# A change to a kernel

A Trainium2 kernel in Tile for eight cores. Each change is traced through the code before it is run; then its result is given, and at the end why.

## The inputs

From the reference program:

~~~python
D_MODEL = 1024
BATCH = 1
SEQ = 128
DEPTH = 1
DEC_BATCH = 1
DEC_SEQ = 512
PAST_LEN = 128
GRID_W = 64
N_DIFF_HEADS = 4
DIFF_HEAD_DIM = 64
ATT_WIDTH = N_DIFF_HEADS * 2 * DIFF_HEAD_DIM
N_FOURIER_GROUPS = 4
FOURIER_GROUP_DIM = 128
FOURIER_WIDTH = N_FOURIER_GROUPS * FOURIER_GROUP_DIM
MIX_WIDTH = ATT_WIDTH + FOURIER_WIDTH
IN_WIDTH = 3 * ATT_WIDTH + FOURIER_WIDTH
ROPE_BASE = 10000.0
Q_BLOCK = 128
N_PEER_HEADS = 8
PEER_KEY_DIM = 256
N_KEYS = 128
N_EXPERTS = N_KEYS * N_KEYS
PEER_TOPK = 16
TOKEN_BLOCK = 128
EPS = 1e-6
kernel_name = "hybrid_diffattn_fnet_peer_dit_step"
_drawn_inputs = setup_float32
def setup_float32(seed: int = 0) -> dict:
    key = jax.random.key(0)
    ks = jax.random.split(key, 24)
    f32 = jnp.float32
    nrm = lambda k, shp, sc: jax.random.normal(k, shp, f32) * sc
    D = D_MODEL
    cshape = (DEC_BATCH, DEPTH, PAST_LEN, N_DIFF_HEADS, 2 * DIFF_HEAD_DIM)
    return {
        "x_prompt": nrm(ks[0], (BATCH, SEQ, D), 1.0),
        "x_sample": nrm(ks[1], (DEC_BATCH, DEC_SEQ, D), 1.0),
        "cache_k": nrm(ks[2], cshape, 1.0),
        "cache_v": nrm(ks[3], cshape, 1.0),
        "c": nrm(ks[4], (DEC_BATCH, D), 1.0),
        "c_ctx": nrm(ks[5], (D,), 1.0),
        "w_mod": nrm(ks[6], (DEPTH, D, 6 * D), D ** -0.5),
        "b_mod": nrm(ks[7], (DEPTH, 6 * D), 0.01),
        "norm1_g": 1.0 + nrm(ks[8], (DEPTH, D), 0.05),
        "w_in": nrm(ks[9], (DEPTH, D, IN_WIDTH), D ** -0.5),
        "lam_q1": nrm(ks[10], (DEPTH, DIFF_HEAD_DIM), 0.1),
        "lam_k1": nrm(ks[11], (DEPTH, DIFF_HEAD_DIM), 0.1),
        "lam_q2": nrm(ks[12], (DEPTH, DIFF_HEAD_DIM), 0.1),
        "lam_k2": nrm(ks[13], (DEPTH, DIFF_HEAD_DIM), 0.1),
        "subln_g": 1.0 + nrm(ks[14], (DEPTH, 2 * DIFF_HEAD_DIM), 0.05),
        "w_fourier": nrm(ks[15], (DEPTH, N_FOURIER_GROUPS, FOURIER_GROUP_DIM, FOURIER_GROUP_DIM), FOURIER_GROUP_DIM ** -0.5),
        "w_out": nrm(ks[16], (DEPTH, MIX_WIDTH, D), MIX_WIDTH ** -0.5),
        "norm2_g": 1.0 + nrm(ks[17], (DEPTH, D), 0.05),
        "w_query": nrm(ks[18], (DEPTH, D, N_PEER_HEADS * PEER_KEY_DIM), D ** -0.5),
        "sub_keys": nrm(ks[19], (DEPTH, N_PEER_HEADS, 2, N_KEYS, PEER_KEY_DIM // 2), (PEER_KEY_DIM // 2) ** -0.5),
        "expert_u": nrm(ks[20], (DEPTH, N_EXPERTS, D), D ** -0.5),
        "expert_v": nrm(ks[21], (DEPTH, N_EXPERTS, D), 0.5),
        "final_g": 1.0 + nrm(ks[22], (D,), 0.05),
    }
def setup_float32(seed=0):
    import zlib
    import numpy as np
    out = dict(_drawn_inputs(seed))
    spreads = {}
    factors = {'lam_q1': 5.712}
    for name, (base, spread) in spreads.items():
        noise = np.random.default_rng([zlib.crc32(name.encode()), seed]).standard_normal(out[name].shape)
        drawn = base * np.exp(spread * noise) if base else spread * noise
        out[name] = __import__('jax').numpy.asarray(drawn.astype(out[name].dtype))
    for name, factor in factors.items():
        out[name] = (out[name] * factor).astype(out[name].dtype)
    return out
def setup_inputs():
    return {k: jnp.asarray(v).astype(jnp.bfloat16) for k, v in setup_float32(0).items()}
~~~

## The kernel

This version passes the check below. Parts that the changes do not touch are left out, as marked.

~~~python
import numpy as np
import concourse.bass as bass
from concourse import mybir
from concourse.kernels.custom_comms.mesh import tile_mesh_einops_device
BF = mybir.dt.bfloat16
F32 = mybir.dt.float32
I32 = mybir.dt.int32
U16 = mybir.dt.uint16
A = mybir.AluOpType
ACT = mybir.ActivationFunctionType
AX = mybir.AxisListType
ALL = [list(range(8))]
EPS = 1e-6
LAM_INIT = 0.2
CORE8 = ("core_a", "core_b", "hbm")
CORE4 = ("core_a", "core_b")
def input_shard_spec():
    return {
        "w_mod": (None, None, CORE8),
        "b_mod": (None, CORE8),
# ... lines 21 to 26 stand in the diff
def _bf(a):
    import ml_dtypes
    return np.ascontiguousarray(np.asarray(a, np.float64).astype(np.float32).astype(ml_dtypes.bfloat16))
def _tables():
    nf = 16
    inv = 10000.0 ** (-np.arange(nf) / nf)
    tok = np.arange(512)
    ar = (tok // 64)[:, None] * inv
    ac = (tok % 64)[:, None] * inv
    ang = np.concatenate([ar, ar, ac, ac], axis=-1)
# ... lines 37 to 58 left out
def kernel(tc, ins, outs):
# ... lines 60 to 65 left out
    d_ones = nc.inline_tensor(ones_np, name="c_ones")
    d_x1 = [nc.dram_tensor(f"x1_rows{i}", [80, 512], F32) for i in range(2)]
    V, S, G, T, SP = nc.vector, nc.scalar, nc.gpsimd, nc.tensor, nc.sync
    ET = mybir.EngineType
    def act(out, in_, func, **k):
        return S.activation(out, in_, func, **k)
    def gate(dma, after):
        tc.add_manual_dep(dma.ins, after.ins.name, mybir.DependencyInfo(mybir.DependencyClass.Sync, mybir.DependencyReason.DATA), reason="order loads behind an exchange")
    import contextlib
    es = contextlib.ExitStack()
    with es:
        pers = es.enter_context(tc.sbuf_pool(name="pers", bufs=1))
        psA = es.enter_context(tc.psum_pool(name="psA", bufs=2))
        psB = es.enter_context(tc.psum_pool(name="psB", bufs=4))
        es.enter_context(tc.manual_schedule(engines={ET.PE, ET.Activation, ET.DVE, ET.SP}))
        def big(name):
            return psA.tile([128, 2, 512], F32, name=name, tag="big")
        def small(shape, dt, name):
# ... lines 84 to 96 stand in the diff
        ones4 = pers.tile([64, 64], F32, name="ones4")
        x1 = pers.tile([80, 1024], F32, name="x1")
# ... lines 99 to 107 stand in the diff
            V.tensor_scalar(tmp, ss, 1.0 / n, EPS, op0=A.mult, op1=A.add)
            G.tensor_tensor(out, tmp, nhalf[0:out.shape[0], :], op=A.pow)
        with tc.sbuf_pool(name="front", bufs=1) as fr, tc.sbuf_pool(name="fr2", bufs=2) as fr2:
            f0cm = tc.sbuf_pool(name="f0", bufs=1)
            f0 = f0cm.__enter__()
            cc = f0.tile([128, 2, 8], BF, name="cc")
            wm = f0.tile([128, 8, 768], BF, name="wm")
            wmv = ins["w_mod"][0].rearrange("(p j) c -> p j c", j=8)
            def load_wm(q):
                SP.dma_start(out=wm[:, :, 256 * q:256 * q + 256], in_=wmv[:, :, 256 * q:256 * q + 256])
            load_wm(0)
            S.dma_start(out=cc[:, 0, :], in_=ins["c_ctx"][:].rearrange("(p j) -> p j", j=8))
            S.dma_start(out=cc[:, 1, :], in_=ins["c"][0].rearrange("(p j) -> p j", j=8))
# ... lines 121 to 126 left out
            S.dma_start(out=cst[:], in_=d_const[:, :])
# ... lines 128 to 132 left out
            G.dma_start(out=vecb[:], in_=ins["b_mod"][0].rearrange("(a p) -> a p", p=128))
            G.dma_start(out=vec[0:8, :], in_=ins["norm1_g"][0].rearrange("(a p) -> a p", p=128))
            G.dma_start(out=vec[8:16, :], in_=ins["norm2_g"][0].rearrange("(a p) -> a p", p=128))
            G.dma_start(out=vec[16:17, :], in_=ins["subln_g"][:, :])
            G.dma_start(out=vec[17:25, :], in_=ins["final_g"][:].rearrange("(a p) -> a p", p=128))
            lq = fr.tile([1, 4, 64], BF, name="lq")
            for i, n in enumerate(("lam_q1", "lam_k1", "lam_q2", "lam_k2")):
                G.dma_start(out=lq[:, i, :], in_=ins[n][0:1, :])
            one1 = fr.tile([1, 128], F32, name="one1")
            V.memset(one1[:], 1.0)
            xt = f0.tile([128, 5, 1024], BF, name="xt")
            xs = ins["x_sample"][0]
            xp = ins["x_prompt"][0]
            xsm = xs[bass.ds(sh * 256, 256), :].rearrange("(a p) d -> p a d", p=128)
            xso = xs[bass.ds(oh * 256, 256), :].rearrange("(a p) d -> p a d", p=128)
            SP.dma_start(out=xt[:, 0, :], in_=xsm[:, 0])
            SP.dma_start(out=xt[:, 1, :], in_=xsm[:, 1])
            SP.dma_start(out=xt[0:64, 4, :], in_=xp[bass.ds(sh * 64, 64), :])
            SP.dma_start(out=xt[64:128, 4, :], in_=xp[bass.ds(oh * 64, 64), :])
            SP.dma_start(out=xt[:, 2, :], in_=xso[:, 0])
            SP.dma_start(out=xt[:, 3, :], in_=xso[:, 1])
            wi = fr.tile([128, 8, 4, 128], BF, name="wi")
            wiv = ins["w_in"][0].rearrange("(a p) (f h c) -> p a f h c", p=128, f=4, h=4)
            wi_dma = []
            for f in (1, 0, 2, 3):
                wi_dma.append(SP.dma_start(out=wi[:, :, f, :], in_=wiv[:, :, f, bass.ds(hh, 1), :].rearrange("p a h c -> p a (h c)")))
            rp = fr.tile([128, 2, 512], BF, name="rp")
            rpv = d_rope[:, :, :].rearrange("k p t -> p k t")
            SP.dma_start(out=rp[:, :, 0:256], in_=rpv[:, :, bass.ds(sh * 256, 256)])
            SP.dma_start(out=rp[:, :, 256:512], in_=rpv[:, :, bass.ds(oh * 256, 256)])
            ck = fr.tile([128, 128], BF, name="ck")
            cv = fr.tile([128, 128], BF, name="cv")
            SP.dma_start(out=ck[:], in_=ins["cache_k"][0, 0, :, 0, :])
            SP.dma_start(out=cv[:], in_=ins["cache_v"][0, 0, :, 0, :])
            wf = fr.tile([128, 128], BF, name="wf")
            SP.dma_start(out=wf[:], in_=ins["w_fourier"][0, 0])
            DT = fr.tile([128, 4, 2, 256], BF, name="DT")
            SP.dma_start(out=DT[:, 0:2], in_=d_dft[bass.ds(sh, 1), bass.ds(sh * 256, 256)].rearrange("o (a p) k t -> p (o a) (k t)", p=128))
            SP.dma_start(out=DT[:, 2:4], in_=d_dft[bass.ds(sh, 1), bass.ds(oh * 256, 256)].rearrange("o (a p) k t -> p (o a) (k t)", p=128))
            DP = fr.tile([128, 2, 64], BF, name="DP")
# ... lines 173 to 186 stand in the diff
            th = f0.tile([128, 2, 8], F32, name="th")
            act(th[:], cc[:], ACT.Tanh, scale=0.5)
            V.tensor_scalar(th[:], th[:], 0.5, 0.5, op0=A.mult, op1=A.add)
            sf = f0.tile([128, 2, 8], F32, name="sf")
            V.tensor_tensor(sf[:], th[:], cc[:], op=A.mult)
            sc = f0.tile([128, 8, 4], BF, name="sc")
            scv = sc[:].rearrange("p j c -> p c j")
            V.tensor_copy(scv[:, 0:2], sf[:])
            V.tensor_tensor(scv[:, 2:4], sf[:], scv[:, 0:2], op=A.subtract)
            xT = fr.tile([128, 8, 768], BF, name="xT")
            ss = fr.tile([128, 5], F32, name="ss")
            rs = fr.tile([128, 5], F32, name="rs")
            rt = fr.tile([128, 5], F32, name="rt")
# ... lines 200 to 207 left out
            def norm_b(t):
                xn = f0.tile([128, 1024], BF, name="xn", bufs=2)
                V.tensor_scalar(xn[:], xt[:, t, :], rs[:, t:t + 1], None, op0=A.mult)
                pt = small([128, 8, 128], BF, "pxt")
                for d in range(8):
                    T.transpose(pt[:, d, :], xn[:, d * 128:(d + 1) * 128], ident)
                XN[t] = pt
            def norm_c(t, eng=None):
                a, b = cols[t]
                (S.copy if eng is S else V.tensor_copy)(xT[:, :, a:b], XN[t][:])
            pvb = small([128, 6], BF, "pvb")
            T.transpose(pvb[:], vecb[:], cst[0:6, 0:6])
            V.tensor_copy(vecT[:, 25:31], pvb[:])
            def warm_pe(n, width=512):
                pwm = big("pwm")
                for _ in range(n):
                    T.matmul(pwm[:, 0, 0:width], ident, cst[:, 0:width], start=True, stop=True)
            warm_pe(2)
            pm = small([128, 6, 4], F32, "pmod")
            for ct in range(6):
                if ct in (2, 4):
                    warm_pe(4 if ct == 2 else 1)
# ... lines 230 to 233 left out
            V.tensor_tensor(mc3, pm[:, :, 0:2], vecT[:, 25:31].unsqueeze(2).broadcast_to([128, 6, 2]), op=A.add)
            mdone = V.tensor_tensor(mc3, pm[:, :, 2:4], mc3, op=A.add)
            tile_mesh_einops_device(tc, modall[:].rearrange("p (r a) c -> p r (a c)", r=8), modc[:], repeat="R p f -> S p R f", replica_groups=ALL)
            gate(wi_dma[0], mdone)
            pv_ = small([128, 25], BF, "pvec")
            T.transpose(pv_[:], vec[:], cst[0:25, 0:25])
            V.tensor_copy(vecT[:, 0:25], pv_[:])
            warm_pe(4)
            A1 = fr.tile([128, 8, 2], F32, name="A1")
            hT = xT
            def modulate(d, lo, hi, c, eng):
                o = hT[:, d, lo:hi]
                if eng is S:
                    act(o, o, ACT.Identity, scale=A1[:, d, c:c + 1], bias=modall[:, d, c:c + 1])
                else:
                    eng.tensor_scalar(o, o, A1[:, d, c:c + 1], modall[:, d, c:c + 1], op0=A.mult, op1=A.add)
            lj = fr.tile([1, 2, 64], F32, name="lj")
            ld = fr.tile([1, 2], F32, name="ld")
# ... lines 252 to 256 left out
            warm_pe(2, 256)
            norm_r(1)
            norm_b(1)
            warm_pe(2, 256)
# ... lines 261 to 263 left out
            warm_pe(2, 256)
            norm_r(2)
            norm_c(1)
            V.tensor_scalar(A1[:], modall[:, 8:16, :], 1.0, None, op0=A.add)
            V.tensor_tensor(A1[:], A1[:], vecT[:, 0:8].unsqueeze(2).broadcast_to([128, 8, 2]), op=A.mult)
# ... lines 269 to 272 left out
            for d in range(8):
                modulate(d, 0, 256, 1, S if d % 2 else V)
                modulate(d, 256, 384, 0, G if d % 2 else (S if d % 4 else V))
            kT = fr.tile([128, 768], BF, name="kT")
            pkA = big("pkA")
            pkB = big("pkB")
            pq = small([128, 320], F32, "pq")
            for d in range(8):
                T.matmul(pkA[:, 0, 0:384], wi[:, d, 1, :], hT[:, d, 0:384], start=(d == 0), stop=(d == 7))
            norm_c(2, S)
# ... lines 283 to 285 left out
            kraw = fr.tile([128, 2, 256], BF, name="kraw")
            qT = fr.tile([128, 320], BF, name="qT")
            qraw = fr.tile([128, 256], BF, name="qraw")
            modulate(0, 384, 640, 1, V)
            modulate(1, 384, 640, 1, S)
# ... lines 291 to 293 left out
            S.copy(kraw[:, 0, :], pkA[:, 0, 0:256])
# ... lines 295 to 298 left out
            S.copy(kT[:, 384:512], pkA[:, 0, 256:384])
            V.tensor_scalar(qT[:, 256:320], pq[:, 256:320], 0.125, None, op0=A.mult)
            vfs = fr.tile([128, 5, 256], BF, name="vfs")
            kvp = fr.tile([64, 256], BF, name="kvp")
            wi3 = wi[:].rearrange("p a f c -> p a (f c)")
            PVF = {}
            def vf(t):
                a, b = cols[t]
                lo = 256 if t < 4 else 128
                pvf = small([128, 512], F32, "pvf")
# ... lines 309 to 311 left out
            def vfc(t):
                S.copy(vfs[:, t, :], PVF[t][:, 256:512])
                if t == 4:
                    S.copy(kvp[:], PVF[t][0:64, 128:384])
            PU = {}
            def utile(a, eng):
                if a not in PU:
                    pu = PU[a] = small([128, 8, 128], BF, "pu")
                    for d in range(8):
                        T.transpose(pu[:, d, :], UN[a][:, d * 128:(d + 1) * 128], ident)
                if eng is None:
                    return
                pu = PU[a]
                return (V.tensor_copy if eng == "v" else S.copy)(UT[:, :, a * 128:a * 128 + 128], pu[:])
            sb = fr.tile([128, 8, 2, 40], BF, name="sb")
# ... lines 327 to 331 left out
            for i in range(3):
                MX[i] = fr.tile([128, 2], F32, name=f"mx{i}")
                ZZ[i] = fr.tile([128, 2], F32, name=f"zz{i}")
                RR[i] = fr.tile([128, 2], F32, name=f"rr{i}")
                SO[i] = fr.tile([128, 1], F32, name=f"so{i}")
                RO[i] = fr.tile([128, 1], F32, name=f"ro{i}")
                TM[i] = fr.tile([128, 1], F32, name=f"tm{i}")
            def scores(i, m):
                r = slice(64 * m, 64 * m + 64)
                if i == 2:
                    p = small([128, 128], F32, "psp")
                    T.matmul(p[0:64, :], qT[r, 256:320], kT[r, 384:512], start=True, stop=True)
                    PS[i, m, "v"] = p[0:64, :]
                else:
                    p = big("ps")
# ... lines 347 to 364 left out
            def sw(i):
                n, k = NQ[i], NK[i]
                V.reciprocal(RR[i][0:n, 1:2], ZZ[i][0:n, 1:2])
                V.tensor_scalar(RR[i][0:n, 0:1], ZZ[i][0:n, 0:1], lam[0:n, :], RR[i][0:n, 1:2], op0=A.mult, op1=A.mult)
                G.tensor_scalar(RR[i][0:n, 1:2], ZZ[i][0:n, 0:1], ZZ[i][0:n, 0:1], EPS, op0=A.mult, op1=A.mult)
                e0, e1 = EE[i, 0][0:n, 0:k], EE[i, 1][0:n, 0:k]
                return V.scalar_tensor_tensor(e1, e1, RR[i][0:n, 0:1], e0, op0=A.mult, op1=A.add)
            def sT(i, eng="s"):
                n, k = NQ[i], NK[i]
                nb = k // 128
                pw = small([128, 5, 128], BF, "pw")
                for b in range(nb):
                    T.transpose(pw[:, b, 0:n], EE[i, 1][0:n, b * 128:(b + 1) * 128], cst[0:n, 0:n])
                wT = fr2.tile([128, 5, 128], BF, name="wT")
                (V.tensor_copy if eng == "v" else S.copy)(wT[:, 0:nb, 0:n], pw[:, 0:nb, 0:n])
                WT[i] = wT
            def spv(i):
                n, nb = NQ[i], NK[i] // 128
                po = small([128, 128], F32, "po")
# ... lines 384 to 389 left out
            def snorm_a(i):
                n = NQ[i]
                V.tensor_scalar(TM[i][0:n, :], SO[i][0:n, :], 1.0 / 128, RR[i][0:n, 1:2], op0=A.mult, op1=A.add)
                G.tensor_tensor(RO[i][0:n, :], TM[i][0:n, :], nhalf[0:n, :], op=A.pow)
            def snorm_b(i):
                n = NQ[i]
                V.tensor_scalar(AN[i][0:n, :], PO[i][0:n, :], RO[i][0:n, :], 1.0 - LAM_INIT, op0=A.mult, op1=A.mult)
            def sout(i):
                n = NQ[i]
                pa = small([128, 128], BF, "pa")
                T.transpose(pa[:, 0:n], AN[i][0:n, :], cst[0:n, 0:n])
                o = sb[:, :, 0, 16 * i:16 * i + 16] if i < 2 else sb[:, :, 0, 32:40]
                return V.tensor_scalar(o, pa[:, 0:n].rearrange("p (r i) -> p r i", r=8), vecT[:, 16:17], None, op0=A.mult)
            PR = {}
            def rope_a(raw, tag):
                pr = PR[tag] = small([128, 256], F32, "prr")
                T.matmul(pr[:], rotm, raw, start=True, stop=True)
            def rope(dst, raw, cs, tag):
# ... lines 408 to 410 left out
                ta = fr.tile([128, 256], BF, name=f"ta{tag}")
                tb = fr.tile([128, 256], BF, name=f"tb{tag}")
                V.tensor_tensor(ta[:], raw, rp[:, 0, cs], op=A.mult)
                V.tensor_tensor(tb[:], pr[:], rp[:, 1, cs], op=A.mult)
                V.tensor_tensor(dst, ta[:], tb[:], op=A.add)
            f0cm.__exit__(None, None, None)
            f1cm = tc.sbuf_pool(name="f1", bufs=1, reuse_waits="tile")
            f1 = f1cm.__enter__()
            wo = f1.tile([128, 8, 1024], BF, name="wo")
            wov = ins["w_out"][0].rearrange("(a p) c -> p a c", p=128)
            for a in range(0, 8, 2):
                SP.dma_start(out=wo[:, a:a + 2, :], in_=wov[:, a:a + 2, :])
            for s_ in range(2):
# ... lines 424 to 429 stand in the diff
            rope(kT[:, 128:384], kraw[:, 0, :], slice(0, 256), 1)
            for d in range(8):
                T.matmul(pkB[:, 1, 0:256], wi[:, d, 1, :], hT[:, d, 384:640], start=(d == 0), stop=(d == 7))
            vf(0)
            S.copy(kraw[:, 1, :], pkB[:, 1, 0:256])
            rope_a(kraw[:, 1, :], 2)
            V.tensor_tensor(lj[:], lqv[:, :, 0, :], lqv[:, :, 1, :], op=A.mult)
            V.tensor_reduce(ld[:], lj[:], axis=AX.X, op=A.add)
            pck = small([128, 128], BF, "pck")
            T.transpose(pck[:], ck[:], ident)
            S.copy(kT[:, 0:128], pck[:])
# ... lines 441 to 452 left out
            V.tensor_scalar(ld[:, 0:1], ld[:, 1:2], ld[:, 0:1], LAM_INIT, op0=A.subtract, op1=A.subtract)
            sexp(0, 0)
            smax(0, 1)
            vf(1)
            pcd = small([128, 256], F32, "pcd")
            T.matmul(pcd[:, 0:128], cdm, wf[:], start=True, stop=True)
# ... lines 459 to 468 stand in the diff
            smax(1, 0)
            sexp(1, 0)
            scores(1, 1)
            smax(1, 1)
            sexp(1, 1)
            sT(2)
# ... lines 475 to 486 left out
            pf = big("pf")
# ... lines 488 to 491 left out
            S.copy(fc[:, 0:512], pf[:, 0, :])
# ... lines 493 to 500 left out
            pfot = big("pfo")
            pfo = pfot[:, 0, 0:320]
            T.matmul(pfo[:, 0:256], cdw[:, 0, :], fc[:, 0:256], start=True, stop=False)
            T.matmul(pfo[:, 0:256], cdw[:, 1, :], fc[:, 256:512], start=False, stop=True)
            T.matmul(pfo[:, 256:320], cdw[:, 0, :], fc[:, 512:576], start=True, stop=False)
            T.matmul(pfo[:, 256:320], cdw[:, 1, :], fc[:, 576:640], start=False, stop=True)
            for b in range(2):
                S.copy(sb[:, :, 1, 16 * b:16 * b + 16], pfo[:, 128 * b:128 * b + 128].rearrange("p (r i) -> p r i", r=8))
            S.copy(sb[:, :, 1, 32:40], pfo[:, 256:320].rearrange("p (r i) -> p r i", r=8))
# ... lines 510 to 521 stand in the diff
            g1row = f1.tile([80, 1024], BF, name="g1row")
            gex = f1.tile([128, 8, 80], BF, name="gex")
            gex2 = pers.tile([128, 2, 3, 2, 16, 2], BF, name="gex2")
            A2 = f1.tile([128, 8, 2], F32, name="A2")
            A2e = f1.tile([128, 8, 80], F32, name="A2e")
            B2e = f1.tile([128, 8, 80], F32, name="B2e")
            def expand(dst, src):
                gate(G.tensor_copy(dst[:, :, 0:64], src[:, :, 1:2].broadcast_to([128, 8, 64])), salast)
                gate(G.tensor_copy(dst[:, :, 64:80], src[:, :, 0:1].broadcast_to([128, 8, 16])), salast)
            expand(gex[:], modall[:, 16:24, :])
            gate(G.tensor_scalar(A2[:], modall[:, 32:40, :], 1.0, None, op0=A.add), salast)
            G.tensor_tensor(A2[:], A2[:], vecT[:, 8:16].unsqueeze(2).broadcast_to([128, 8, 2]), op=A.mult)
            expand(A2e[:], A2[:])
            expand(B2e[:], modall[:, 24:32, :])
            for b in range(2):
# ... lines 537 to 550 stand in the diff
            mvp = mixT[:, :, 64:80].rearrange("p (k h) (s t) -> p k h s t", k=2, s=2)
            for k in range(2):
                mcopy = V.tensor_copy(mvs[:, k], rvv[:, :, :, k, 0:32])
                V.tensor_copy(mvp[:, k], rvv[:, :, :, k, 32:40])
            ss2 = f1.tile([80, 4], F32, name="ss2")
            rs2 = f1.tile([80, 1], F32, name="rs2")
            tm2 = f1.tile([80, 1], F32, name="tm2")
            jk2 = f1.tile([80, 512], BF, name="jk2")
            for k, (lo, hi) in enumerate(((0, 320), (320, 640), (640, 896), (896, 1024))):
                pot = small([128, 512], F32, "po1")
                po = pot[0:80, 0:hi - lo]
                for kt in range(8):
                    T.matmul(po, mixT[:, kt, :], wo[:, kt, lo:hi], start=(kt == 0), stop=(kt == 7))
# ... lines 564 to 576 stand in the diff
            xh = [f1.tile([80, 512], BF, name=f"xh{i}") for i in range(2)]
            ph = [small([128, 4, 80], BF, f"ph{i}") for i in range(2)]
            h2f = [f1.tile([128, 4, 80], F32, name=f"h2f{i}") for i in range(2)]
            V.tensor_scalar(xh[0][:], x1[:, 0:512], rs2[:], None, op0=A.mult)
            V.tensor_scalar(xh[1][:], x1[:, 512:1024], rs2[:], None, op0=A.mult)
            for i in range(2):
                for d in range(4):
# ... lines 584 to 591 stand in the diff
            tile_mesh_einops_device(tc, h2a[1][:].rearrange("p r d t -> p r (d t)"), h2[1][:].rearrange("p d t -> p (d t)"), repeat="R p f -> S p R f", replica_groups=ALL, stream="h1")
            kva = f1.tile([64, 8, 256], BF, name="kva")
            gate(G.tensor_copy(iof[:], iow[:].unsqueeze(2).broadcast_to([128, 128, 16])), h2last)
# ... lines 595 to 603 stand in the diff
            for hf in range(2):
                SP.dma_start(out=d_x1[hf][:, :], in_=x1[:, 512 * hf:512 * hf + 512])
            f1cm.__exit__(None, None, None)
        with tc.sbuf_pool(name="pe0", bufs=1, reuse_waits="tile") as p0:
            rcm2 = tc.sbuf_pool(name="pe2", bufs=2, reuse_waits="tile")
            pe2 = rcm2.__enter__()
# ... lines 610 to 617 stand in the diff
                for k in lists:
                    V.match_replace(wrk[:, k, :], dst[:, k, 0:8], src[:, k, :], low)
                for k in lists:
                    V.max(dst[:, k, 8:16], wrk[:, k, :])
            AC = {}
            def acs(e):
                return acA[:, e, :] if e < 3 else AC[0][:, 640 * (e - 3):640 * (e - 2)]
            def u_mm(pu2, e, i):
                for hf in range(2):
                    for d in range(4):
                        T.matmul(pu2[:, hf, 0:320], UT[:, 4 * i + d, e * 128:(e + 1) * 128], h2a[i][:, hf * 4:hf * 4 + 4, d, :], start=(i == 0 and d == 0), stop=(i == 1 and d == 3))
            def u_act(pu2, e):
                act(acs(e).rearrange("p (a b) -> p a b", a=2), pu2[:, :, 0:320], ACT.Gelu)
            def u_step(e):
                pu2 = big("pu2")
# ... lines 633 to 728 stand in the diff
            XY = []
            def xy(j, part=2):
                sl = slice(16 * CH[j], 16 * CH[j] + 16)
                bc = lambda i: eT[:, i, sl].unsqueeze(1).broadcast_to([128, 128, 16])
                if part != 1:
                    X = pg2_.tile([128, 128, 16], BF, name="X")
                    V.tensor_tensor(X[:], bc(0), iof[:], op=A.is_equal)
                    V.tensor_tensor(X[:], X[:], bc(2), op=A.mult)
# ... lines 737 to 741 left out
            def gmm(j):
                X, Y = XY[j]
                gs = pg2_.tile([128, 8, 16, 16], BF, name="gs")
                for q in range(4):
                    pgt = small([128, 4, 128], F32, "pgt")
                    for i in range(4):
                        T.matmul(pgt[:, i, :], Y[:, :, 4 * q + i], X[:, :, 4 * q + i], start=True, stop=True)
                    S.copy(gs[:].rearrange("p s i t -> p (s i) t")[:, :, 4 * q:4 * q + 4], pgt[:].rearrange("p t i -> p i t"))
                g_ = p0.tile([128, 8, 16, 16], BF, name=f"gr{j}")
                tile_mesh_einops_device(tc, g_[:].rearrange("p r i t -> p r (i t)"), gs[:].rearrange("p s i t -> p s (i t)"), rearrange="R p S f -> S p R f", replica_groups=ALL)
                gr[CH[j]] = g_
# ... lines 753 to 776 stand in the diff
            pe2 = vcm.__enter__()
            x1c = pers.tile([64, 5, 256], F32, name="x1c", tag="ut")
            for hf in range(2):
                SP.dma_start(out=x1c[32 * hf:32 * hf + 32], in_=d_x1[hf][:, :].rearrange("(j p) (q c) -> (p q) j c", j=5, q=2))
            acv = lambda t: t.rearrange("p e (r t) -> p e r t", r=8)
# ... lines 782 to 784 left out
            def mk_aT(j):
                aT = pe2.tile([128, 16, 8, 16], BF, name="aT")
                g_ = gr[j][:].rearrange("p r i t -> p i r t")
                V.tensor_tensor(aT[:, 0:3], acv(acA[:])[:, :, :, 16 * j:16 * j + 16], g_[:, 0:3], op=A.mult)
                for lo, hi in ((3, 14), (14, 16)) if j == CH[0] else ((3, 16),):
                    V.tensor_tensor(aT[:, lo:hi], acv(AC[0][:, 0:8320].rearrange("p (e t) -> p e t", t=640))[:, lo - 3:hi - 3, :, 16 * j:16 * j + 16], g_[:, lo:hi], op=A.mult)
                aTs[j] = aT
            def fin_a(j):
                x2 = x1c[:, j, :]
                tmp = pe2.tile([64, 256], F32, name="tmp")
                last = V.tensor_tensor(tmp[:], reds[j][:], g2c[:, 1 if j < 4 else 0, :], op=A.mult)
                V.tensor_tensor(x2, tmp[:], x2, op=A.add)
# ... lines 797 to 801 left out
            def fin_b(j):
                x2 = x1c[:, j, :]
                r3 = pe2.tile([64, 1], F32, name="r3")
                ps3 = big("ps3")
                T.matmul(ps3[0:64, 0, 0:1], ones4[:], s3s[j][:], start=True, stop=True)
# ... lines 807 to 809 left out
                V.scalar_tensor_tensor(yb[:], x2, r3[:], g2c[:, 2, :], op0=A.mult, op1=A.mult)
                ya = pe2.tile([128, 1024], BF, name="ya")
                for hf in range(2):
                    cs = slice(512 * hf, 512 * hf + 512)
                    if j < 4:
                        tile_mesh_einops_device(tc, ya[:, cs], yb[32 * hf:32 * hf + 32, :], repeat="R (p q) c -> S (R p) (q c)", sizes={"q": 2}, replica_groups=ALL, stream=f"ag{hf}")
                    else:
                        for s_ in range(2):
                            r0 = 32 * hf + 16 * s_
                            tile_mesh_einops_device(tc, ya[64 * s_:64 * s_ + 64, cs], yb[r0:r0 + 16, :], repeat="R (p q) c -> S (R p) (q c)", sizes={"q": 2}, replica_groups=ALL, stream=f"ag{hf}")
                yas[j] = ya
            def fin_c(j, after=None):
                o = SP.dma_start(out=outs[1][0, 128 * j:128 * j + 128, :] if j < 4 else outs[0][0], in_=yas[j][:])
                if after is not None:
                    gate(o, after)
            mk_aT(CH[0])
            mk_aT(CH[1])
            for n, j in enumerate(CH):
# ... lines 828 to 830 left out
                for k, (lo, hi) in enumerate(((0, 512), (512, 1024)) if n < 4 else ((0, 512), (512, 768), (768, 1024))):
                    pvv = small([128, 512], F32, "pvv")
# ... lines 833 to 840 left out
                    S.copy(part[:, lo:hi], pvv[:, 0:hi - lo])
                    if hi % 512 == 0:
                        hf = hi // 512 - 1
                        tile_mesh_einops_device(tc, red[32 * hf:32 * hf + 32, :], part[:, 512 * hf:512 * hf + 512], reduce="R (S p) (q c) -> S (p q) c", sizes={"q": 2}, op=A.add, replica_groups=ALL, stream="rs")
# ... lines 845 to 852 left out
~~~

## The check

Each version is built for the chip and then run in the instruction-level simulator with its race detector on. The run must end, and the outputs must be finite and agree with the reference within bounds. A version can fail by a data race, a semaphore race, a deadlock, NaN or inf, wrong values, a read of memory that it has not written, or a refusal by the build. The simulator fills memory that was never written with NaN and refuses most reads of bytes that still belong to an earlier tile. Tile gives a tile its slot at its first write; tiles of one tag take their slots in the order in which the code first writes them, while other ready work may be reordered; a deadlock over slots is found when the kernel is built. The race detector takes semaphore waits and drains, with what follows from them, as order. Queue order serves between TensorE's matmuls and transposes, except in the row-tile case below; on another engine it does not order a compute instruction's write after an earlier compute instruction's read, whatever the distance. It also counts as data races, when nothing orders them, two engines on one PSUM bank and 32-partition quadrant, reads included; two matmuls from different row tiles of one tiling mode into one bank and quadrant; and two Pool instructions in which different Q7 cores both read or both write the same 16 partitions, the cores being counted from each operand's start partition. A wait on an engine's compute instruction covers its earlier compute instructions. Most reads of SBUF or PSUM bytes last written under another tensor's name are refused, padding included.

## Change 1, to the kernel above

~~~diff
--- before.py
+++ after.py
@@ -21,6 +21,8 @@
         "cache_k": (None, None, None, CORE4, None),
         "cache_v": (None, None, None, CORE4, None),
         "w_fourier": (None, CORE4, None, None),
+        "w_query": (None, None, CORE8),
+        "sub_keys": (None, CORE8, None, None, None),
         "expert_u": (None, CORE8, None),
         "expert_v": (None, CORE8, None),
     }
@@ -84,13 +86,13 @@
             return psB.tile(shape, dt, name=name, tag="small")
         UT = pers.tile([128, 8, 2048], BF, name="UT", tag="ut")
         big32 = pers.tile([128, 16, 1024], BF, name="big32", tag="wq")
-        WQ = big32[:].rearrange("p (d a) c -> p d (a c)", a=2)
+        wq = pers.tile([128, 8, 256], BF, name="wqs")
         cst = pers.tile([128, 512], BF, name="cst")
         ident = cst[:, 0:128]
         rotm = cst[:, 128:256]
         cdm = cst[:, 256:384]
         nsd = cst[:, 384:512]
-        skT = pers.tile([128, 16, 128], BF, name="skT")
+        skT = pers.tile([128, 2, 128], BF, name="skT")
         modall = pers.tile([128, 48, 2], F32, name="modall")
         vecT = pers.tile([128, 31], F32, name="vecT")
         g2c = pers.tile([64, 3, 256], BF, name="g2c")
@@ -99,9 +101,9 @@
         nhalf = pers.tile([128, 1], F32, name="nhalf")
         lam = pers.tile([128, 1], F32, name="lam")
         iof = pers.tile([128, 128, 16], BF, name="iof")
-        io4 = pers.tile([80, 512], I32, name="io4")
+        io4 = pers.tile([128, 512], I32, name="io4")
         acA = pers.tile([128, 3, 640], BF, name="acA")
-        qTs = pers.tile([128, 16, 80], BF, name="qTs")
+        qTs = pers.tile([128, 2, 640], BF, name="qTs")
         h2 = [pers.tile([128, 4, 80], BF, name=f"h2_{i}") for i in range(2)]
         h2a = [pers.tile([128, 8, 4, 80], BF, name=f"h2a_{i}") for i in range(2)]
         def rstd(out, ss, n, tmp):
@@ -173,14 +175,13 @@
             SP.dma_start(out=DP[0:64], in_=d_dfp[bass.ds(sh, 1), bass.ds(sh * 64, 64)].rearrange("o p k t -> (o p) (k t)"))
             SP.dma_start(out=DP[64:128], in_=d_dfp[bass.ds(sh, 1), bass.ds(oh * 64, 64)].rearrange("o p k t -> (o p) (k t)"))
             uv = ins["expert_u"][0].rearrange("(a p) d -> p a d", p=128)
-            UN1 = fr.tile([128, 5, 1024], BF, name="UN1")
-            UN = [big32[:, a, :] for a in range(4)] + [UN1[:, a, :] for a in range(5)]
-            for a in range(0, 4, 2):
-                SP.dma_start(out=big32[:, a:a + 2, :], in_=uv[:, a:a + 2, :])
-            for a in range(0, 4, 2):
-                SP.dma_start(out=UN1[:, a:a + 2, :], in_=uv[:, a + 4:a + 6, :])
+            UN = [big32[:, a, :] for a in range(16)]
+            def load_u(a):
+                return SP.dma_start(out=big32[:, a:a + 2, :], in_=uv[:, a:a + 2, :])
+            load_u(0)
+            load_u(2)
             xo = fr.tile([80, 1024], BF, name="xo")
-            skn = fr.tile([128, 16, 128], BF, name="skn")
+            skn = fr.tile([128, 2, 128], BF, name="skn")
             G.iota(io4[:], pattern=[[0, 4], [1, 128]], base=0, channel_multiplier=0)
             iow = fr.tile([128, 128], I32, name="iow")
             G.iota(iow[:], pattern=[[1, 128]], base=0, channel_multiplier=0)
@@ -424,6 +425,11 @@
                 for b in range(2):
                     SP.dma_start(out=xo[32 * s_ + 16 * b:32 * s_ + 16 * b + 16, :], in_=xs[bass.ds(pid * 16 + (256 * s_ + 128 * b), 16), :])
                 SP.dma_start(out=xo[64 + 8 * s_:72 + 8 * s_, :], in_=xp[bass.ds(pid * 8 + 64 * s_, 8), :])
+            skd = SP.dma_start(out=skn[:], in_=ins["sub_keys"][0, 0].rearrange("p n k -> n p k"))
+            SP.dma_start(out=ones4[:], in_=d_ones[:, :])
+            SP.dma_start(out=wq[:], in_=ins["w_query"][0].rearrange("(a p) c -> p a c", p=128))
+            load_u(4)
+            load_u(6)
             cdw = fr.tile([128, 2, 128], BF, name="cdw")
             fc = fr.tile([128, 640], BF, name="fc")
             rope(qT[:, 0:256], qraw[:], slice(0, 256), 0)
@@ -459,10 +465,8 @@
             T.matmul(pcd[:, 128:256], nsd, wf[:], start=True, stop=True)
             plam = small([128, 1], F32, "plam")
             T.matmul(plam[:], one1[:], ld[:, 0:1], start=True, stop=True)
-            utile(0, None)
             sexp(0, 1)
             S.copy(cdw[:].rearrange("p a b -> p (a b)"), pcd[:])
-            utile(0, "s")
             V.tensor_copy(lam[:], plam[:])
             sw(2)
             scores(1, 0)
@@ -510,12 +514,9 @@
             sout(0)
             snorm_b(1)
             salast = sout(1)
-            skd = SP.dma_start(out=skn[:].rearrange("p a b -> p (a b)"), in_=ins["sub_keys"][0].rearrange("h p (a b) k -> (h p a) (b k)", b=16))
-            SP.dma_start(out=ones4[:], in_=d_ones[:, :])
-            wqv = ins["w_query"][0].rearrange("(a p) c -> p a c", p=128)
-            for d in (4, 5, 6, 7, 2, 3):
-                q_ = SP.dma_start(out=WQ[:, d, :], in_=wqv[:, d, :])
-                if d == 5:
+            for a in range(8, 16, 2):
+                q_ = load_u(a)
+                if a == 8:
                     gate(q_, salast)
             rv = f1.tile([128, 8, 2, 40], BF, name="rv")
             tile_mesh_einops_device(tc, rv[:].rearrange("p r k t -> p r (k t)"), sb[:].rearrange("p r k t -> p r (k t)"), rearrange="R p S f -> S p R f", replica_groups=ALL)
@@ -537,14 +538,20 @@
                 for c in range(3):
                     src = modall[:, 40:48, c] if c < 2 else vecT[:, 17:25]
                     gate(G.tensor_copy(gex2[:, b, c], src.rearrange("p (h q b) -> p b h q", h=2, b=2)[:, b].unsqueeze(2).broadcast_to([128, 2, 16, 2])), salast)
-            utile(1, "s")
-            warm_pe(2)
+            psk = small([128, 2, 128], BF, "psk")
+            for i in range(2):
+                T.transpose(psk[:, i, :], skn[:, i, :], ident)
+            S.copy(skT[:], psk[:])
+            utile(0, "v")
+            utile(1, "v")
+            utile(2, "s")
+            utile(3, "v")
             for hf in range(2):
                 pg = small([128, 512], F32, "pg")
                 for d in range(4):
                     T.matmul(pg[0:80, d * 128:(d + 1) * 128], gex[:, hf * 4 + d, :], ident, start=True, stop=True)
                 S.copy(g1row[:, hf * 512:hf * 512 + 512], pg[0:80, :])
-            utile(2, "v")
+            utile(4, "s")
             mixT = f1.tile([128, 8, 80], BF, name="mixT")
             rvv = rv[:].rearrange("p (h s) k t -> p h s k t", s=2)
             mvs = mixT[:, :, 0:64].rearrange("p (k h) (s t) -> p k h s t", k=2, s=2)
@@ -564,13 +571,8 @@
                 V.tensor_tensor(x1[:, lo:hi], po, g1row[:, lo:hi], op=A.mult)
                 (G if k < 2 else V).tensor_tensor(x1[:, lo:hi], x1[:, lo:hi], xo[:, lo:hi], op=A.add)
                 act(jk2[:, 0:hi - lo], x1[:, lo:hi], ACT.Square, accum_out=ss2[:, k:k + 1])
-            def psk_(g, eng):
-                psk = small([128, 8, 128], BF, "psk")
-                for i in range(8):
-                    T.transpose(psk[:, i, :], skn[:, g * 8 + i, :], ident)
-                (V.tensor_copy if eng == "v" else S.copy)(skT[:].rearrange("p h (a b) -> p b h a", b=16)[:, 8 * g:8 * g + 8], psk[:].rearrange("p b (h a) -> p b h a", a=8))
-            utile(3, "s")
-            utile(4, "s")
+            utile(5, "s")
+            utile(6, "s")
             warm_pe(4)
             V.tensor_reduce(tm2[:], ss2[:], axis=AX.X, op=A.add)
             rstd(rs2[:], tm2[:], 1024, tm2[:])
@@ -584,8 +586,6 @@
                     T.transpose(ph[i][:, d, :], xh[i][:, d * 128:(d + 1) * 128], cst[0:80, 0:80])
             V.tensor_tensor(h2f[0][:], ph[0][:], A2e[:, 0:4], op=A.mult)
             V.tensor_tensor(h2[0][:], h2f[0][:], B2e[:, 0:4], op=A.add)
-            for d in range(2):
-                SP.dma_start(out=WQ[:, d, :], in_=wqv[:, d, :])
             tile_mesh_einops_device(tc, h2a[0][:].rearrange("p r d t -> p r (d t)"), h2[0][:].rearrange("p d t -> p (d t)"), repeat="R p f -> S p R f", replica_groups=ALL, stream="h0")
             V.tensor_tensor(h2f[1][:], ph[1][:], A2e[:, 4:8], op=A.mult)
             h2last = V.tensor_tensor(h2[1][:], h2f[1][:], B2e[:, 4:8], op=A.add)
@@ -595,9 +595,8 @@
             kvl = f1.tile([64, 256], BF, name="kvl")
             V.tensor_copy(kvl[:], kvp[:])
             tile_mesh_einops_device(tc, kva[:], kvl[:], repeat="R p f -> S p R f", replica_groups=ALL)
-            utile(5, "s")
-            psk_(0, "s")
-            utile(6, "v")
+            for a in range(7, 14):
+                utile(a, "v" if a in (9, 11, 13) else "s")
             for i in range(2):
                 for s in range(2):
                     SP.dma_start(out=outs[2 + i][0, 0, s * 64:s * 64 + 64, :, :], in_=kva[:].rearrange("p (h s) f -> p h s f", s=2)[:, :, s, i * 128:(i + 1) * 128])
@@ -610,8 +609,8 @@
             rcm = tc.sbuf_pool(name="pe1", bufs=1, reuse_waits="tile")
             pe = rcm.__enter__()
             vv = ins["expert_v"][0].rearrange("(a p) d -> p a d", p=128)
-            s_sb = pe.tile([80, 16, 128], F32, name="s_sb")
-            v16 = pe.tile([80, 16, 16], F32, name="v16")
+            s_sb = pe.tile([128, 10, 128], F32, name="s_sb")
+            v16 = pe.tile([128, 10, 16], F32, name="v16")
             def top2(dst, src, wrk, low, lists):
                 for k in lists:
                     V.max(dst[:, k, 0:8], src[:, k, :])
@@ -633,96 +632,88 @@
                 for i in range(2):
                     u_mm(pu2, e, i)
                 u_act(pu2, e)
-            for g in range(4):
-                pq2 = small([128, 4, 80], F32, "pq2")
-                for i in range(4):
-                    hp = g * 4 + i
-                    for d in (0, 1, 2, 3, 4, 5, 6, 7):
-                        T.matmul(pq2[:, i, :], WQ[:, d, hp * 128:(hp + 1) * 128], h2[d // 4][:, d % 4, :], start=(d == 0), stop=(d == 7))
-                if g == 1:
-                    psk_(1, "v")
-                S.copy(qTs[:, g * 4:g * 4 + 4, :], pq2[:])
-            AC[0] = pers.tile([128, 16384], BF, name="ac", tag="wq")
-            unl = AC[0][:, 8320:15488].rearrange("p (a c) -> p a c", c=1024)
-            q_ = SP.dma_start(out=UN1[:, 4, :], in_=uv[:, 8, :])
-            gate(q_, h2last)
-            for a in range(7):
-                SP.dma_start(out=unl[:, a, :], in_=uv[:, 9 + a, :])
-            UN += [unl[:, a, :] for a in range(7)]
+            pq2 = [big(f"pq2_{c}") for c in range(2)]
+            for i in range(2):
+                for c in range(2):
+                    for hf in range(2):
+                        for d in range(4):
+                            T.matmul(pq2[c][:, hf, 0:320], wq[:, 4 * i + d, c * 128:(c + 1) * 128], h2a[i][:, hf * 4:hf * 4 + 4, d, :], start=(i == 0 and d == 0), stop=(i == 1 and d == 3))
+            for c in range(2):
+                S.copy(qTs[:, c, :].rearrange("p (a b) -> p a b", a=2), pq2[c][:, :, 0:320])
             VV = p0.tile([128, 16, 1024], BF, name="VV")
             for g in range(0, 16, 2):
                 SP.dma_start(out=VV[:, g:g + 2, :], in_=vv[:, g:g + 2, :])
-            for g in range(4):
+            u_step(0)
+            for g in range(3):
+                nt = 2 if g < 2 else 1
                 pss = small([128, 512], F32, "pss")
-                for i in range(4):
-                    T.matmul(pss[0:80, i * 128:(i + 1) * 128], qTs[:, g * 4 + i, :], skT[:, g * 4 + i, :], start=True, stop=True)
-                V.scalar_tensor_tensor(s_sb[:, g * 4:g * 4 + 4, :].rearrange("p a b -> p (a b)").bitcast(I32), pss[0:80, :].bitcast(I32), -128, io4[:], op0=A.bitwise_and, op1=A.bitwise_or)
-                top2(v16, s_sb, s_sb, -3.0e38, range(4 * g, 4 * g + 4))
-            pu01 = [big(f"pu2_{e}") for e in range(2)]
-            for i in range(2):
-                for e in range(2):
-                    u_mm(pu01[e], e, i)
-            for e in range(2):
-                u_act(pu01[e], e)
+                for i in range(nt):
+                    for c in range(2):
+                        T.matmul(pss[:, i * 256 + c * 128:i * 256 + c * 128 + 128], qTs[:, c, 128 * (2 * g + i):128 * (2 * g + i) + 128], skT[:, c, :], start=True, stop=True)
+                w = 256 * nt
+                V.scalar_tensor_tensor(s_sb[:, g * 4:g * 4 + 2 * nt, :].rearrange("p a b -> p (a b)").bitcast(I32), pss[:, 0:w].bitcast(I32), -128, io4[:, 0:w], op0=A.bitwise_and, op1=A.bitwise_or)
+                top2(v16, s_sb, s_sb, -3.0e38, range(4 * g, 4 * g + 2 * nt))
+            u_step(1)
+            utile(14, "s")
             u_step(2)
-            utile(7, "s")
+            utile(15, "s")
+            AC[0] = pers.tile([128, 13 * 640], BF, name="ac", tag="wq")
             pg2 = big("pg2")
             for b in range(2):
                 for c in range(3):
                     T.matmul(pg2[0:64, b, c * 128:(c + 1) * 128], gex2[:, b, c].rearrange("p h a q -> p (h a q)"), ident, start=True, stop=True)
             S.copy(g2c[:].rearrange("p c (b k) -> p b c k", b=2), pg2[0:64, :, 0:384].rearrange("p b (c k) -> p b c k", c=3))
             u_step(3)
-            utile(8, "s")
-            u_step(4)
-            ii = pe.tile([80, 256], I32, name="ii")
+            ii = pe.tile([128, 160], I32, name="ii")
             V.tensor_scalar(ii[:], v16[:].rearrange("p a b -> p (a b)").bitcast(I32), 127, None, op0=A.bitwise_and)
-            fi = pe.tile([80, 8, 2, 16], F32, name="fi")
+            fi = pe.tile([128, 5, 2, 16], F32, name="fi")
             V.tensor_copy(fi[:].rearrange("p a b c -> p (a b c)"), ii[:])
             V.tensor_scalar(fi[:, :, 0, :], fi[:, :, 0, :], 128.0, 128.0, op0=A.mult, op1=A.add)
             v4 = v16[:].rearrange("p (h b) r -> p h b r", b=2)
-            cand = pe.tile([80, 8, 54], F32, name="cand")
-            code = pe.tile([80, 8, 54], F32, name="code")
+            cand = pe.tile([128, 5, 54], F32, name="cand")
+            code = pe.tile([128, 5, 54], F32, name="code")
             for (i0, ni, nj, o) in ((0, 1, 16, 0), (1, 1, 8, 16), (2, 2, 5, 24), (4, 4, 3, 34), (8, 8, 1, 46)):
                 for dst_, src in ((cand, v4), (code, fi[:])):
                     V.tensor_tensor(
                         dst_[:, :, o:o + ni * nj].rearrange("p h (i j) -> p h i j", j=nj),
-                        src[:, :, 0, i0:i0 + ni].unsqueeze(3).broadcast_to([80, 8, ni, nj]),
-                        src[:, :, 1, 0:nj].unsqueeze(2).broadcast_to([80, 8, ni, nj]), op=A.add)
-            t16 = pe.tile([80, 8, 16], F32, name="t16")
-            cw = pe.tile([80, 8, 54], F32, name="cw")
-            for h in range(0, 8, 4):
-                top2(t16, cand, cw, -3.0e38, range(h, h + 4))
-            mk = pe.tile([80, 8, 54], F32, name="mk")
-            V.tensor_tensor(mk[:], cand[:], t16[:, :, 15:16].broadcast_to([80, 8, 54]), op=A.is_ge)
-            V.tensor_tensor(cand[:], cand[:], t16[:, :, 0:1].broadcast_to([80, 8, 54]), op=A.subtract)
+                        src[:, :, 0, i0:i0 + ni].unsqueeze(3).broadcast_to([128, 5, ni, nj]),
+                        src[:, :, 1, 0:nj].unsqueeze(2).broadcast_to([128, 5, ni, nj]), op=A.add)
+            t16 = pe.tile([128, 5, 16], F32, name="t16")
+            cw = pe.tile([128, 5, 54], F32, name="cw")
+            for h in range(0, 5, 5):
+                top2(t16, cand, cw, -3.0e38, range(h, h + 5))
+            mk = pe.tile([128, 5, 54], F32, name="mk")
+            V.tensor_tensor(mk[:], cand[:], t16[:, :, 15:16].broadcast_to([128, 5, 54]), op=A.is_ge)
+            V.tensor_tensor(cand[:], cand[:], t16[:, :, 0:1].broadcast_to([128, 5, 54]), op=A.subtract)
             act(cand[:], cand[:], ACT.Exp)
             V.tensor_tensor(cand[:], cand[:], mk[:], op=A.mult)
-            zz = pe.tile([80, 8], F32, name="zz")
+            zz = pe.tile([128, 5], F32, name="zz")
             V.tensor_reduce(zz[:], cand[:], axis=AX.X, op=A.add)
             V.reciprocal(zz[:], zz[:])
-            key = pe.tile([80, 8, 54, 2], U16, name="key")
-            V.tensor_tensor(key[:].bitcast(BF)[:, :, :, 0], cand[:], zz[:].unsqueeze(2).broadcast_to([80, 8, 54]), op=A.mult)
+            key = pe.tile([128, 5, 54, 2], U16, name="key")
+            V.tensor_tensor(key[:].bitcast(BF)[:, :, :, 0], cand[:], zz[:].unsqueeze(2).broadcast_to([128, 5, 54]), op=A.mult)
             V.tensor_tensor(key[:, :, :, 1], code[:], mk[:], op=A.mult)
             kf = key[:].rearrange("p h c b -> p h (c b)").bitcast(F32)
-            k16 = pe.tile([80, 8, 16], F32, name="k16")
-            for h in range(0, 8, 4):
-                top2(k16, kf, cw, -1.0, range(h, h + 4))
+            k16 = pe.tile([128, 5, 16], F32, name="k16")
+            for h in range(0, 5, 5):
+                top2(k16, kf, cw, -1.0, range(h, h + 5))
             kk = k16[:].rearrange("p h k -> p (h k)")
-            ex = pe.tile([80, 2, 128], I32, name="ex")
+            ex = pe.tile([128, 2, 80], I32, name="ex")
             V.tensor_scalar(ex[:, 0, :], kk.bitcast(I32), 23, None, op0=A.logical_shift_right)
             V.tensor_scalar(ex[:, 1, :], kk.bitcast(I32), 16, 127, op0=A.logical_shift_right, op1=A.bitwise_and)
-            exb = pe.tile([80, 3, 128], BF, name="exb")
-            V.tensor_scalar(exb[:, 0, :], ex[:, 0, :], -1.0, None, op0=A.add)
-            V.tensor_copy(exb[:, 1, :], ex[:, 1, :])
-            V.tensor_copy(exb[:, 2, :], kk.bitcast(BF).rearrange("p (k b) -> p k b", b=2)[:, :, 0])
-            for e in range(5, 8):
+            exb = pe.tile([128, 5, 3, 16], BF, name="exb")
+            V.tensor_scalar(exb[:, :, 0, :], ex[:, 0, :].rearrange("p (h k) -> p h k", k=16), -1.0, None, op0=A.add)
+            V.tensor_copy(exb[:, :, 1, :], ex[:, 1, :].rearrange("p (h k) -> p h k", k=16))
+            V.tensor_copy(exb[:, :, 2, :], kk.bitcast(BF).rearrange("p (h k b) -> p h k b", b=2, k=16)[:, :, :, 0])
+            for e in range(4, 8):
                 u_step(e)
-                utile(4 + e, "s")
-            pe3 = small([128, 3, 80], BF, "pe3")
-            for i in range(3):
-                T.transpose(pe3[:, i, :], exb[:, i, :], cst[0:80, 0:80])
+            pe3 = small([128, 640], BF, "pe3")
+            for i in range(5):
+                T.transpose(pe3[0:48, i * 128:i * 128 + 128], exb[:, i].rearrange("p c k -> p (c k)"), ident)
+            el = pers.tile([48, 640], BF, name="el")
+            V.tensor_copy(el[:], pe3[0:48, :])
             eT = pers.tile([128, 3, 80], BF, name="eT")
-            V.tensor_copy(eT[:], pe3[:])
+            tile_mesh_einops_device(tc, eT[:], el[:].rearrange("q (s t) -> q s t", s=8), rearrange="R (c p) S f -> S (R p) c f", sizes={"c": 3}, replica_groups=ALL)
             pg2_ = pe2
             gr = {}
             CH = [4, 0, 1, 2, 3]
@@ -753,24 +744,20 @@
             xy(0)
             xy(1)
             u_step(8)
-            utile(12, "s")
             u_step(9)
-            utile(13, "s")
+            u_step(10)
             gmm(0)
-            u_step(10)
-            utile(14, "s")
+            u_step(11)
             xy(2)
             gmm(1)
             xy(3)
-            u_step(11)
-            utile(15, "s")
+            u_step(12)
             gmm(2)
-            u_step(12)
+            u_step(13)
             xy(4)
             gmm(3)
-            u_step(13)
+            u_step(14)
             gmm(4)
-            u_step(14)
             u_step(15)
             rcm.__exit__(None, None, None)
             vcm = tc.sbuf_pool(name="pv", bufs=2, reuse_waits="tile")
~~~

### Trace

1. Hunks in order.
 - Shard spec: `w_query` split on columns, `sub_keys` on heads.
 - Persistent tiles: `WQ` view dropped, new `wq` [128,8,256]; `skT` becomes [128,2,128]; `io4` gets 128 partitions; `qTs` becomes [128,2,640].
 - Front loads: `UN1` dropped, `UN` is now all 16 rows of `big32`, `load_u(0)`, `load_u(2)`; `skn` shrinks.
 - After the `xo` loads: `skn`, `ones4`, `wq`, `load_u(4)`, `load_u(6)`.
 - `utile(0, ...)` removed from the attention part.
 - After `salast`: `load_u(8..14)`, with the gate on a=8.
 - `psk` transposes and `utile(0..4)` around the g1 row; `utile(5)`, `utile(6)` later; old `psk_` and late WQ loads removed.
 - `utile(7..13)` after the kv exchange.
 - `s_sb`, `v16` become 128 partitions by 10 lists.
 - Query, scores and top-k rewritten for one head and 640 tokens; `AC` becomes 13*640; `el` and an exchange into `eT` added.
 - Late `utile` calls removed, `u_step` order shifted.

2. Shapes of the split inputs. `sub_keys` [1,8,2,128,128] split on axis 1 gives `[0, 0]` of shape [2,128,128]; "p n k -> n p k" fills `skn` [128,2,128]. `w_query` [1,1024,2048] by 8 gives 256 columns, one head; "(a p) c -> p a c" fills `wq` [128,8,256]. A core that holds head r of one holds head r of the other, both being cut by CORE8. Head order does not alter the sum over heads.

3. Does `wq = pers.tile(..., name="wqs")` collide with tag "wq" of `big32`, if the default tag is the variable name? `h2 = [pers.tile(..., name=f"h2_{i}") ...]` keeps two tiles live in a bufs=1 pool under no single variable, so an explicit name gives the tag. "wqs" is not "wq". Closed.

4. Expert rows. `load_u` covers a, a+1 for a = 0,2,4,6,8,10,12,14: all 16. The `utile` calls are 0..4, 5, 6, 7..13, 14, 15: all 16. Every load stands before its transpose. For example, `utile(5)` reads row 5 from `load_u(4)`, and `utile(15, "s")` reads row 15 from a=14. No printed line still names `UN1`, `WQ` or `wqv`.

5. Does the gate stall SP in a cycle? `gate(q_, salast)` makes SP wait on `sout(1)`. That needs attention inputs, and those of them loaded on SP are issued earlier (`wi`, `rp`, `ck`, `cv`, `wf`, `DT`, `DP`). `wo` and `xo` also precede it. No cycle among printed lines.

6. `AC[0] = pers.tile([128, 13 * 640], ..., tag="wq")` takes the `big32` slot. Its first write is `u_act` of e=3; e=0,1,2 go to `acA`. The last reader of `big32` is the PE transpose of `utile(15, "s")`, issued before `u_step(3)`. ACT waits for that PE work, which depends on no AC write, so the slot comes free. Widths: e=15 uses 640*12..640*13 = 8320, the end of the tile. `mk_aT` reads 0:8320, all written by e=3..15 (3; 4..7; 8..15 each once).

7. PSUM slots. "big" is two slots of two banks: `pq2[0]`, `pq2[1]` take both. `u_step(0)` then needs one and waits on `S.copy(qTs[:, 0...], pq2[0])`, ahead of its own Gelu on ACT; no deadlock. "small" tiles each fit a bank: `psk` 512 B, `pu` 2048 B, `pss` 2048 B, `pe3` 640*2 = 1280 B. In `utile(0..4)` the copies alternate DVE and ACT. Each is issued right after its transposes, so at most four tiles wait with copies that need nothing later. Tiles live at the same time are in different banks, so DVE and ACT do not meet between them.

8. Accumulation. `pq2[c][:, hf, 0:320]`: each (c, hf) pair has its own bank, start at i=0,d=0 and stop at i=1,d=3, with the groups interleaved over i. Four banks, one group each. The Trainium skill's PSUM page says a starting matmul clears bits over its own bank, so none clears another's. `pss` holds four regions in one bank, but each is a single start-and-stop matmul, K=128, so clearing bits loses no partial sum.

9. Token order. `h2a[i][:, hf*4:hf*4+4, d, :]` streams 4 ranks of 80 tokens, 320 columns. `qTs[:, c, :]` split a=2 makes 640 columns ordered (rank, token). Chunk 4i+d of `wq` matches `h2a[i]` index d. Both halves are read only after their exchanges, which write `h2a` as tiles.

10. Scores. g=0: columns 0:256 and 256:512 are token tiles 0, 1; `s_sb[:, 0:4]`. g=1: tiles 2, 3, lists 4..7. g=2: nt=1, tile 4, `s_sb[:, 8:10]`, w=256, lists 8, 9. Slot = 2*tile + c, as `v4`'s "(h b) r" with b=2 expects. `io4[:, 0:w]` repeats 0..127, written on 128 partitions by the unchanged iota. The DVE operation has one PSUM input (`pss`) and one SBUF input.

11. Top-k tail. Candidate pieces end at 46+8 = 54. `top2` over range(0,5) covers all five. `k16` flattens to 80. `ex` [128,2,80] views as [5,16], and `kk.bitcast(BF)` of 160 splits as 5*16*2. `exb` is fully written: c=0, 1, 2 each [128,5,16].

12. Transposes into `pe3`: each input [128,48] gives [48,128] at columns 128*i, i=4 ending at 640. Rows 0:48 only are written and only those are read into `el`. Even unit-step bf16 runs, so the transpose's pair rule from the PSUM page holds. Is row 48 upward read? `V.tensor_copy(el[:], pe3[0:48, :])` shows it is not.

13. The exchange. `el` as [48,8,80]; "R (c p) S f -> S (R p) c f", c=3 so p=16. Rank R (its head) lands on partitions 16R..16R+15, with fields weight and indices in c, and 80 tokens of core S. All 128*3*80 elements of `eT` are covered, and the index h*16+k is what the old transpose produced. The consumer `bc(i)` slices `eT[:, i, sl]` unchanged.

14. Can the DMA behind it be addressed? Source partition c*16+p and destination partition 16R+p with c in the free dimension cannot both be one partition-leading pattern. The DMA page of the Trainium skill warns that partition steps in a later dimension mis-address. `"R (p q) c -> S (R p) (q c)"` shows the helper accepting grouped partitions with `sizes`, but there p and q stay in order. The helper's body is not printed; this remains a risk, not a fault.

15. Is `eT` written by a peer before this core has freed the bytes? It has its own tag in `pers` and no earlier tenant. `el` likewise. After `xy` starts, nothing rewrites them.

16. Space. Persistent: +4096 (`wq`) −3584 (`skT`) +1280 (`el`) = +1792 B. Front loses 10240 (`UN1`) and 3584 (`skn`); `s_sb` alone loses 3072 in the expert part. In the last phase the printed `pers` (about 104 KB) and `p0` (53,248 B) leave roughly 55 KB below the usable limit for `pe2` and `pv`. No pressure appears.

17. Later order. `xy(0)` on DVE waits for the exchange; its producers are DVE's `el` copy and the peers' same point, all earlier. `gmm(0)` follows `u_step(10)` on PE, while `gmm` needs `xy(0)` only. Nothing earlier in any queue waits on these.

18. Weighing. No fault is established. The riskiest new access is the partition-splitting exchange into `eT`. Its coverage closes by "R (c p) S f -> S (R p) c f" with 8*16 partitions; the unseen helper keeps some doubt, as a refusal or wrong addressing. The reuse of `big32` by `AC` closes on `utile(15, "s")` standing before it. Forecast: the version passes.

Verdict before the run: it passes the check (chance of passing: 76 in 100).

### Result

The version passed the check.

## Why change 1 passed

A near version deadlocked:

~~~text
concourse.bass_interp.DeadlockException: Deadlock detected!
Tile wq_107 (needed by I-470, InstDMACopy from kernel.py::430) is waiting for a slot of tag 'wq' (without tag= or offset=, a tile's tag is its name) of pool 'pers' (bufs=1); all of that tag's slots are held by big32_106.
If the tiles on a line above must be live at the same time, raise bufs= for their tag or give some of them another tag.
Core 0, ins I-471, InstDMACopy from kernel.py::180 deadlocked waiting for instruction I-470, InstDMACopy from kernel.py::430 to start in instruction I-471
[cut]
~~~

From that version to this one:

~~~diff
--- before.py
+++ after.py
@@ -87,5 +87,5 @@
         UT = pers.tile([128, 8, 2048], BF, name="UT", tag="ut")
         big32 = pers.tile([128, 16, 1024], BF, name="big32", tag="wq")
-        wq = pers.tile([128, 8, 256], BF, name="wq")
+        wq = pers.tile([128, 8, 256], BF, name="wqs")
         cst = pers.tile([128, 512], BF, name="cst")
         ident = cst[:, 0:128]
~~~

The near version broke at the new persistent tile `wq`. Pool `pers` has `bufs=1`, and `big32` already holds tag "wq" through `tag="wq"`. The message states the rule: "without tag= or offset=, a tile's tag is its name". The passing line `wq = pers.tile([128, 8, 256], BF, name="wqs")` therefore gets a tag of its own.

The near version differs only in `name="wq"`. There, wq_107 waited for the single slot, which big32_106 held. Its first write is the DMA I-470 from line 430, which by the line counts of the diff is `SP.dma_start(out=wq[:], in_=ins["w_query"][0]...)`; it comes after `load_u(0)` and `load_u(2)` have written `big32`. The next SP load, I-471, stood behind it; it comes from line 180, the DMA inside `load_u`, so it is `load_u(4)`, which writes `big32` again. So the holder of the slot still had accesses to come behind the request for that slot, and `utile` reads of later rows depended on them. Nothing could free the slot.

The intended tenant, `AC[0] = pers.tile([128, 13 * 640], BF, name="ac", tag="wq")`, does not meet this. Its first write is the Gelu of e=3, after `utile(15, "s")`, the last read of `big32`.

On a chip. No chip run of this version is shown, and a pass in the simulator leaves that open.

The trace in hindsight. Step 3 decided it: it asked whether "wqs" collides with tag "wq" and closed it. Its inference from the `h2` list reached the rule that the message prints.

One false step. Step 7 says of `utile(0..4)` that "the copies alternate DVE and ACT". The calls are "v", "v", "s", "v", "s", so rows 0 and 1 both go to DVE; the slot argument does not turn on it. Step 17's "`gmm` needs `xy(0)` only" holds for the operands of `gmm(0)`, which also takes `pgt` slots and copies on ACT.

The pass settles, for the simulator, step 14's doubt about the unseen exchange helper. Step 16's totals for the last phase count the tiles of `pers` and `p0` only.

To carry over. When a change adds a tile to a bufs=1 pool, compare its name, which is its tag when none is given, with every explicit tag of that pool, and check that no holder of the shared slot is still to be written or read after the newcomer's first write.
